# A change to a kernel

A Trainium2 kernel in raw Bass. Each change is traced through the code before it is run; then its result is given, and at the end why.

## The inputs

From the reference program:

~~~python
D_MODEL = 1024
BATCH = 1
SEQ = 256
DEPTH = 2
GRID_W = 64
CTX_LEN = 256
EPS = 1e-6
FOURIER_HEADS = 4
FOURIER_HEAD_DIM = D_MODEL // 8
FOURIER_WIDTH = FOURIER_HEADS * FOURIER_HEAD_DIM
HEAD_DIM = 64
N_Q_HEADS = (D_MODEL // 2) // HEAD_DIM
N_KV_HEADS = 2
GQA_GROUP = N_Q_HEADS // N_KV_HEADS
ATTN_WIDTH = N_Q_HEADS * HEAD_DIM
KV_WIDTH = N_KV_HEADS * HEAD_DIM
Q_END = FOURIER_WIDTH + ATTN_WIDTH
IN_WIDTH = Q_END + 2 * KV_WIDTH
MIX_WIDTH = FOURIER_WIDTH + ATTN_WIDTH
WINDOW = 128
BLOCK = 128
ROPE_THETA = 10000.0
POOL_WINDOWS = (2, 4, 8, 16)
POOL_GROUP = D_MODEL // len(POOL_WINDOWS)
FFN_HIDDEN = ((-(-8 * D_MODEL // 3)) + 255) // 256 * 256
N_EVEN = (DEPTH + 1) // 2
N_ODD = DEPTH // 2
DEPTH_2 = 1
DN_HEADS = 8
DN_HEAD_DIM = 128
DN_W = DN_HEADS * DN_HEAD_DIM
DN_CONV = 4
DN_CHUNK = 64
NSA_HEADS = 16
NSA_GROUPS = 4
NSA_REP = NSA_HEADS // NSA_GROUPS
NSA_HEAD_DIM = 64
NSA_W = NSA_HEADS * NSA_HEAD_DIM
NSA_KV_W = NSA_GROUPS * NSA_HEAD_DIM
NEG = -1e30
def setup_inputs(seed=0):
    out = dict(first_inputs(seed))
    for name, value in second_inputs(seed + 1).items():
        if name != "x":
            out[name + "_2"] = value
    return out
def setup_inputs(seed=0):
    import zlib
    import numpy as np
    out = dict(_drawn_inputs(seed))
    spreads = {}
    factors = {'ctx': 2.927,
     'norm_mix_g': 3.026,
     'attn_sink': 64.0,
     'norm_mix_2': 4.391,
     'dn_out_norm_2': 8.0,
     'nsa_q_norm_2': 8.0,
     'nsa_k_norm_cmp_2': 200.0,
     'nsa_k_norm_slc_2': 92.262,
     'nsa_k_norm_win_2': 34.4,
     'cmp_pos_k_2': 8.0,
     'cmp_pos_v_2': 29.736,
     'norm_mlp_2': 12.586}
    for name, (base, spread) in spreads.items():
        noise = np.random.default_rng([zlib.crc32(name.encode()), seed]).standard_normal(out[name].shape)
        drawn = base * np.exp(spread * noise) if base else spread * noise
        out[name] = __import__('jax').numpy.asarray(drawn.astype(out[name].dtype))
    for name, factor in factors.items():
        out[name] = (out[name] * factor).astype(out[name].dtype)
    return out
~~~

## The kernel

This version passes the check below. Parts that the changes do not touch are left out, as marked.

~~~python
from contextlib import ExitStack
import numpy as np
import concourse.bass as bass
from concourse import mybir
F32 = mybir.dt.float32
F32R = mybir.dt.float32r
ALU = mybir.AluOpType
ACT = mybir.ActivationFunctionType
AX = mybir.AxisListType.X
D = 1024
T = 256
KT = 8
EPS = 1e-6
# ... lines 14 to 25 left out
def weight_plan():
    p = []
    def add(name, n, size=SLOT, split=True, first=0):
        p.extend((name, first + i, size, split) for i in range(n))
# ... lines 30 to 40 left out
    for layer in range(2):
# ... lines 42 to 44 left out
        for j in range(22):
            add(f"w13_{layer}", 1, first=j)
            if ADA_UP[layer](j):
                of, i = next(rows)
                add(f"adaT{of}", 1, split=False, first=i)
        for j in range(11):
            add(f"w2_{layer}", 1, first=j)
            if ADA_DOWN[layer](j):
                of, i = next(rows)
                add(f"adaT{of}", 1, split=False, first=i)
        if layer == 0:
# ... lines 56 to 66 stand in the diff
    add("gn", 8)
    add("gd", 8)
    add("wout2", 4)
    extra.append((len(p) + NSLOT, len(p) + 32, NEXTRA))
    add("up", 16)
    add("down", 16)
    return p, extra
COLS = {}
_at = 0
for _name, _n in [("c", 16), ("ab0", 48), ("ab1", 48), ("nm", 16), ("nf", 16), ("ps", 8), ("fg", 8),
# ... lines 77 to 96 left out
class Mark:
# ... lines 98 to 101 left out
    def up(self, *steps):
        self.n += 1
        for s in steps:
            assert self.value.setdefault(s, self.n) == self.n, s
        return self.sem, 1
    def note(self, step):
        assert self.value.setdefault(step, self.n) == self.n, step
    def now(self):
        return self.sem, self.n
    def at(self, *step):
        step = step[0] if len(step) == 1 else step
        return self.sem, self.value[step] if self.counted else 0
# ... lines 114 to 116 left out
    def wait_ge(self, sem, value):
        if self.seen.get(id(sem), 0) < value:
            self.seen[id(sem)] = value
            self.eng.wait_ge(sem, value)
# ... lines 121 to 129 left out
    def take(self, *until):
        i = self.n % self.count
        self.n += 1
        before, self.until[i] = self.until[i], until
        return i, before
class Flow:
# ... lines 136 to 160 left out
    def used(self, c):
# ... lines 162 to 175 left out
    def take(self, name, ahead=AHEAD):
        n = self.unit
        c, o, size = UNITS[n]
        assert PLAN[c][0] == name, (name, PLAN[c])
        if o == 0:
            assert c == self.chunk, (name, c, self.chunk)
            self.chunk += 1
        self.unit += 1
        new = self.split_to(n)
        for k in range(n + 1, min(n + ahead + 1, len(UNITS))):
            if k >= self.split:
                if self.uheld[k % NUNIT] or not self.may_load(UNITS[k][0]):
                    break
                new += self.split_to(k)
        self.fetch()
        return n, new
    def done(self, n):
        self.uheld[n % NUNIT] = False
# ... lines 194 to 196 left out
PLAN, EXTRA = weight_plan()
NS = NSLOT + NEXTRA
def slots_of_plan():
    slot_of, earlier = [], []
    last = [-1] * NS
# ... lines 202 to 206 left out
        last[m] = c
# ... lines 208 to 224 left out
NORMS = ("mix0", "ctx", "ffn0", "mix1", "ffn1", "fin", "mix2", "mlp2")
# ... lines 226 to 229 left out
def program(nc, a):
    ctx = ExitStack()
    with ctx:
        area = [ctx]
        def sb(name, shape, dt=F32):
            return area[-1].enter_context(nc.sbuf_tensor("sb_" + name, shape, dt))
        def gap(n, size):
            sb(f"gap{n}", [128, size // 4])
        def sem(name):
            return ctx.enter_context(nc.semaphore(name))
# ... lines 240 to 243 left out
        bank = [ctx.enter_context(nc.psum_tensor(f"bank{i}", [128, 512], F32)) for i in range(8)]
        RG, RO, RA = (0, 1, 2), (3, 7), (4, 5, 6)
        RGS, RAS = (0, 1), (2, 4, 5, 6)
        pe, act, dve, pool = Mark(sem("s_pe")), Mark(sem("s_act")), Mark(sem("s_dve")), Mark(sem("s_pool"))
        hi_done, lo_dve = Mark(sem("s_hi")), Mark(sem("s_lo_dve"))
        s_slot = [sem(f"s_slot{i}") for i in range(NS)]
        s_col, s_con0, s_x, s_c, s_ctx, s_con1, s_con2 = [sem(f"s_in{i}") for i in range(7)]
# ... lines 251 to 257 left out
        xh = sb("xh", [128, KT, T], F32R)
        xl = sb("xl", [128, KT, T], F32R)
        sq = sb("sq", [128, KT, T])
        tmp = sb("tmp", [128, 6, T])
        dev = sb("dev", [128, 8, 2])
        mods = sb("mods", [128, 2, 48])
        cmod = sb("cmod", [128, 16])
        scl = sb("scl", [128, 8, 8])
# ... lines 266 to 301 left out
        z8 = sb("z8", [128, 8, T])
# ... lines 303 to 311 left out
        gt = sb("gt", [128, 2, 64])
        beta = sb("beta", [128, 2, 8])
        gg = sb("gg", [128, 2, 8])
        ea = sb("ea", [128, 8])
        gate = sb("gate", [128, 2, 48])
        gw = sb("gw", [128, 2, 2, 8])
        qg = sb("qg", [128, 8])
# ... lines 319 to 367 left out
        def K(name, lo=0, hi=None):
            i, s, e = CON[name]
            return con[i][:, s + lo:(e if hi is None else s + hi)]
        def C(name, lo=0, hi=None):
            s, e = COLS[name]
            return col[:, s + lo:(e if hi is None else s + hi)]
        def columns(ap, n=128):
            return ap.to_broadcast([128, n])
        def flat(ap):
            return ap.rearrange("p a t -> p (a t)")
# ... lines 378 to 384 left out
        def unit_of(n):
            c, o, size = UNITS[n]
            return chunk(c)[:, o:o + size], whi[:, n % NUNIT, 0:size], wlo[:, n % NUNIT, 0:size]
        def lo_done(n):
            return lo_dve.at(n)
        ones, ident = K("ones"), K("ident")
# ... lines 391 to 411 left out
        def ps_of(step):
            return bank[bank_of.get(step, 0)]
        def ta_of(step):
            return tmp[:, act_tmp.get(step, 0), :]
        def tv_of(step):
            return tmp[:, 3 + dve_tmp.get(step, 0), :]
        def tensor_program(te):
            P, F = Waiter(te), Flow()
            turn, until_of = {}, {}
            def take(of, step, *until):
                b = of[turn.get(of, 0) % len(of)]
                turn[of] = turn.get(of, 0) + 1
                for mark, s in until_of.get(b, ()):
                    P.wait_ge(*mark.at(s))
                until_of[b] = until
                bank_of[step] = b
                return bank[b]
            def mm3(out, wh, wl, rh, rl, start, stop, skip=False):
                te.matmul(out, wh, rh, start=start, stop=False, skip_group_check=skip)
                te.matmul(out, wh, rl, start=False, stop=False, skip_group_check=skip)
                return te.matmul(out, wl, rh, start=False, stop=stop, skip_group_check=skip)
            def product(n, rh, rl, ready, out):
                _, hi, lo = unit_of(n)
                P.wait_ge(*lo_done(n))
# ... lines 436 to 445 left out
            def mean_square(norm, k):
                if k == 0:
                    for t in range(2):
                        take(RA, ("ms", norm, t), (act, ("sd", norm)))
                P.wait_ge(*act.at("sq", norm, k))
                for t in range(2):
                    end = te.matmul(ps_of(("ms", norm, t))[:, t:t + 1], sq[:, k, t * 128:(t + 1) * 128], ones[:, 0:1], start=k == 0, stop=k == KT - 1)
                if k == KT - 1:
                    end.then_inc(*pe.up(("ms", norm)))
            idles = iter(range(100))
            def idle(n):
                for _ in range(n):
                    ps = take(RA, ("idle", next(idles)))
                    te.matmul(ps[:, 0:T], ident, con[0][:, 0:T], start=True, stop=True)
            def mean_square_rest(norm):
                ps = take(RA, ("ms", norm, 0), (act, ("sd", norm)))
                bank_of[("ms", norm, 1)] = bank_of[("ms", norm, 0)]
                P.wait_ge(*pool.at("sum", norm, KT - 2))
                for t in range(2):
                    te.matmul(ps[:, t:t + 1], sq[:, 0, t * 128:(t + 1) * 128], ones[:, 0:1], start=t == 0, stop=False, skip_group_check=True)
                idle(2)
                P.wait_ge(*act.at("sq", norm, KT - 1))
# ... lines 468 to 481 stand in the diff
                    te.transpose(ps[:, t * 128:(t + 1) * 128], ident, ident)
            def opening(name, norm, outs, steps):
                us = [F.take(name)[0] for _ in outs]
                for u in us:
                    P.wait_ge(*lo_done(u))
                for k in range(KT):
                    c = slice(k * 128, (k + 1) * 128)
                    P.wait_ge(*act.at("xh", norm, k))
                    for u, (out, clear) in zip(us, outs):
                        _, hi, lo = unit_of(u)
# ... lines 492 to 494 left out
                    for u, (out, _), step in zip(us, outs, steps):
                        _, hi, _ = unit_of(u)
                        end = te.matmul(out, hi[:, c], xl[:, k, :], start=False, stop=k == KT - 1, skip_group_check=True)
                        if k == KT - 1:
                            end.then_inc(*pe.up(step, ("unit", u)))
# ... lines 500 to 559 left out
            _, hi, lo = unit_of(u)
# ... lines 561 to 632 left out
            for j in range(8):
                u, _ = F.take("mixout")
                ps = take(RG, ("mo", j), (dve, ("h", "ffn0", j)))
                product(u, ah, al, "a", ps[:, 0:T]).then_inc(*pe.up(("mo", j), ("unit", u)))
# ... lines 637 to 639 left out
            def swiglu(layer, norm, after):
# ... lines 641 to 645 left out
                for j in range(NH0):
# ... lines 647 to 649 left out
                    for e in range(2 if j else 0):
                        u, _ = F.take(f"w13_{layer}")
                        product(u, xh, xl, norm, ps[:, e * T:(e + 1) * T]).then_inc(*pe.up(("up", layer, j, e), ("unit", u)))
# ... lines 653 to 656 left out
                for j in range(8):
                    ps = take(RG, ("down", layer, j), (dve, ("h", after, j)))
                    for k in range(NH0):
                        if n % 8 == 0:
                            u, _ = F.take(f"w2_{layer}")
                            _, hi, lo = unit_of(u)
                            P.wait_ge(*lo_done(u))
                        P.wait_ge(*dve.at("hid", layer, k))
                        c = slice((n % 8) * 128, (n % 8 + 1) * 128)
                        end = mm3(ps[:, 0:T], hi[:, c], lo[:, c], hh[:, k, :], hl[:, k, :], k == 0, k == NH0 - 1)
                        steps = [("unit", u)] * (n % 8 == 7) + [("down", layer, j)] * (k == NH0 - 1)
                        if steps:
                            end.then_inc(*pe.up(*steps))
                        if n % 8 == 7:
                            F.done(u)
# ... lines 672 to 680 stand in the diff
                    u, _ = F.take("poolw", 1)
                    _, hi, lo = unit_of(u)
                    P.wait_ge(*lo_done(u))
                for t in range(2):
                    ps = take(RG, ("z", g, t), (act, ("z", g, t)))
                    q = slice(t * 128, (t + 1) * 128)
                    for c in range(2):
                        P.wait_ge(*dve.at("mix1", 2 * g + c))
                        o = (g % 2) * 512 + c * T
                        end = mm3(ps[:, 0:T], xh[:, 2 * g + c, q], xl[:, 2 * g + c, q], hi[:, o:o + T], lo[:, o:o + T], c == 0, c == 1)
                    end.then_inc(*pe.up(("z", g, t), ("unit", u)) if g % 2 and t else pe.up(("z", g, t)))
# ... lines 692 to 697 left out
            for j in range(8):
                ps = take(RG, ("pool", j), (dve, ("h", "ffn1", j)))
                for t in range(2):
                    P.wait_ge(*act.at("z", j // 2, t))
                    o = (j // 2 * 2 + t) * T
                    end = te.matmul(ps[:, 0:T], z8[:, j // 2 * 2 + t, (j % 2) * 128:(j % 2 + 1) * 128], w[:, o:o + T], start=t == 0, stop=t == 1)
                end.then_inc(*pe.up(("pool", j)))
            F.used(c_pool)
            pe.note("poolm")
            mean_square_rest("ffn1")
# ... lines 708 to 728 stand in the diff
                for e in range(2):
                    P.wait_ge(*act.at("f1sq", j - 1 + e))
                    end = column_sums(lambda t: hs[:, t, 2 * e:2 * e + 2], sq[:, (j - 1 + e) % 4, :], 0, heads2)
                end.then_inc(*pe.up(("hs", j)))
            def f1_spread(j):
                ps = take(RA, ("hb", j), (dve, ("nq", j)))
# ... lines 735 to 742 left out
            def f1(j):
                u, _ = F.take("f1")
                ps = take(RG, ("f1", j), (act, ("f1", j)))
                product(u, xh, xl, "mix2", ps[:, 0:T]).then_inc(*pe.up(("f1", j), ("unit", u)))
                if j == 6:
                    compressed2(0)
                if j < 12 and j % 2 == 0 and j > 0:
                    f1_squares(j - 1)
                if j < 12 and j % 2 and j > 1:
                    f1_spread(j - 2)
            def hidden(e):
                ps = take(RO, ("hidden", e), (act, ("hidden", e)))
                P.wait_ge(*dve.at("blocks", e))
                for half in range(2):
# ... lines 757 to 763 left out
                    end.then_inc(*pe.up(("cw1", 2 * e + half)))
# ... lines 765 to 839 left out
            def values2(e):
                two = [take(RG, ("vsw", e, t), (act, ("vsw", e, t))) for t in range(2)]
                for k in range(KT):
                    if k % 4 == 0:
                        u, _ = F.take("tm1")
                        _, hi, lo = unit_of(u)
                        P.wait_ge(*lo_done(u))
                    c = slice((k % 4) * T, (k % 4 + 1) * T)
                    for t in range(2):
                        q = slice(t * 128, (t + 1) * 128)
                        end = mm3(two[t][:, 0:T], xh[:, k, q], xl[:, k, q], hi[:, c], lo[:, c], k == 0, k == KT - 1)
# ... lines 851 to 857 stand in the diff
            compressed(0)
            for j in (5, 6, 7):
                f1(j)
            hidden(1)
            f1(8)
            compressed(1)
# ... lines 864 to 1023 left out
            for p2 in range(4):
# ... lines 1025 to 1032 left out
                if p2 == 0:
                    sums = take(RO, "odss", (dve, "odvar"))[:, 0:16].rearrange("p (t n) -> p t n", t=2)
# ... lines 1035 to 1068 left out
            for j in range(8):
                ps = take(RG, ("mdown", j), (dve, ("out", j)))
                for k in range(NH2):
                    if n % 8 == 0:
                        u, _ = F.take("down")
                        _, hi, lo = unit_of(u)
# ... lines 1075 to 1083 left out
        def scalar_program(sc):
            A, F = Waiter(sc), Flow()
            temps = Turns(3)
            def temp(step, *until):
                i, before = temps.take(*until)
                for mark, s in before:
                    A.wait_ge(*mark.at(s))
                act_tmp[step] = i
                return tmp[:, i, :]
            def split(units):
                for n in units:
                    x, hi, _ = unit_of(n)
# ... lines 1096 to 1099 left out
            def weights(name, ahead=AHEAD):
                n, new = F.take(name, ahead)
                split(new)
                F.done(n)
            def square(norm, k, src, landed_, free):
                if k == 0:
                    A.wait_ge(s_con0, 16)
                    sc.activation(warm[:, :], ones[:, 0:1], ACT.Sqrt).then_inc(*act.up())
                    if free:
                        A.wait_ge(*pe.at(free))
                A.wait_ge(*landed_)
                sc.activation(sq[:, k, :], src[:, k, :], ACT.Square).then_inc(*act.up(("sq", norm, k)))
            def deviation(norm):
                d = dev[:, NORMS.index(norm), :]
                A.wait_ge(*pe.at("ms", norm))
                if norm in ("mix0", "ctx", "mix2"):
                    for t in range(2):
                        sc.activation(d[:, t:t + 1], ps_of(("ms", norm, t))[:, t:t + 1], ACT.Sqrt, bias=C("eps"), scale=1.0 / D).then_inc(*act.up(*[("sd", norm)] * t))
                else:
                    sc.activation(d, ps_of(("ms", norm, 0))[:, 0:2], ACT.Sqrt, bias=C("eps"), scale=1.0 / D).then_inc(*act.up(("sd", norm)))
# ... lines 1120 to 1177 left out
            for i in range(N0 + 3):
# ... lines 1179 to 1203 left out
                if 0 <= i - 3 < N0:
                    j, t = PAIRS0[i - 3]
                    if t == 1:
                        A.wait_ge(*pe.at("pv", i - 3))
                        sc.activation(ah[:, 4 + j, :], ps_of(("o", j))[:, 0:T], ACT.Copy).then_inc(*act.up(("ah", 4 + j)))
# ... lines 1209 to 1214 left out
            def swiglu(layer, norm, after, free):
# ... lines 1216 to 1222 left out
                def store(j):
# ... lines 1224 to 1227 left out
                    sc.activation(hh[:, j, :], ta_of(("silu", layer, j)), ACT.Copy).then_inc(*act.up(("hh", layer, j)))
                for j in range(NH0):
# ... lines 1230 to 1232 left out
                    sc.activation(temp(("silu", layer, j), (dve, ("hid", layer, j))), ps_of(("up", layer, j))[:, 0:T], ACT.Silu).then_inc(*act.up(("silu", layer, j)))
# ... lines 1234 to 1238 left out
                n = 0
                for j in range(8):
                    for k in range(NH0):
                        if n % 8 == 0:
                            weights(f"w2_{layer}")
                        if n % 16 == 15 and ADA_DOWN[layer](n // 16):
# ... lines 1245 to 1250 stand in the diff
            for g in range(4):
                if g % 2 == 0:
                    weights("poolw", 1)
                for t in range(2):
                    A.wait_ge(*pe.at("z", g, t))
                    sc.activation(z8[:, 2 * g + t, :], ps_of(("z", g, t))[:, 0:T], ACT.Copy).then_inc(*act.up(("z", g, t)))
            c = F.raw("poolm")
            for j in range(8):
                square("ffn1", j, h, dve.at("h", "ffn1", j), ("ms", "mix1"))
# ... lines 1260 to 1284 stand in the diff
                    A.wait_ge(*pe.at("hb", j - 4))
                sc.activation(flat(hdev[:, j // 2 % 2, :, :]), ps_of(("hs", j))[:, 0:8], ACT.Sqrt, bias=C("eps"), scale=1.0 / 64).then_inc(*act.up(("hsd", j)))
            def f1(j):
                weights("f1")
                if j == 6:
                    compressed2()
                if j < 12 and j % 2 == 0 and j > 0:
                    f1_deviation(j - 1)
                A.wait_ge(*pe.at("f1", j))
                ps = ps_of(("f1", j))[:, 0:T]
                if j >= 12:
                    sc.activation(kcv[:, j - 12, :], ps, ACT.Copy).then_inc(*act.up(("f1", j)))
                    return
                if j < 4:
                    A.wait_ge(*pe.at("ms", "mix2"))
                else:
                    A.wait_ge(*pe.at("hs", (j - 4) // 2 * 2 + 1))
                sc.activation(sq[:, j % 4, :], ps, ACT.Square).then_inc(*act.up(("f1sq", j)))
                dst = nq[:, j, :] if j < 8 else ksw[:, j - 8, :]
                sc.activation(dst, ps, ACT.Copy).then_inc(*act.up(("f1", j)))
            def hidden(e):
                for half in range(2):
                    F.used(F.raw("cw1"))
                A.wait_ge(*pe.at("cw1", 2 * e + 1))
                if e:
                    A.wait_ge(*pe.at("hidT", 0))
                sc.activation(hrow[:, :], ps_of(("hidden", e))[:, 0:128], ACT.Copy).then_inc(*act.up(("hidden", e)))
            def compressed(e):
                A.wait_ge(*dve.at("cubic", e))
                sc.activation(hx[:, 1, :], hx[:, 1, :], ACT.Tanh, scale=float(np.sqrt(2.0 / np.pi))).then_inc(*act.up(("gelu", e)))
            def compressed2():
                A.wait_ge(*pe.at("kcmp"))
                sc.activation(hx[:, 2, :], ps_of("kcmp")[:, 0:60], ACT.Square).then_inc(*act.up("kcsq"))
                A.wait_ge(*dve.at("kcvar"))
                sc.activation(hx[:, 0, :], hx[:, 2, :], ACT.Sqrt).then_inc(*act.up("kcsd"))
            def cmp_scores(t):
                A.wait_ge(*dve.at("cmax", t))
                pv = pcs[:, t, :, 0:15]
                sc.activation(pv, pv, ACT.Exp).then_inc(*act.up(("cexp", t)))
            def cmp_turn(t):
                A.wait_ge(*pe.at("ptc", t))
                sc.activation(ptc[:, :, t, :], ps_of(("ptc", t))[:, :].rearrange("p (g q) -> p g q", g=4), ACT.Copy).then_inc(*act.up(("ptc", t)))
            def attn_head(i):
                if i < N2:
# ... lines 1329 to 1331 left out
                    for u in range(2):
                        for t, (lo, hi) in enumerate(CUTS):
                            p = ss[:, i % 3, u, lo:hi]
                            sc.activation(p, p, ACT.Exp, bias=x[:, 1, u, t:t + 1], scale=slope((2 * aa + u) * 4 + r), accum_out=x[:, 2, u, t:t + 1]).then_inc(*act.up(("nsexp", i, u, t)))
            def attn_tail(i):
                if 0 <= i - 2 < N2:
                    if i - 2 >= 2:
                        A.wait_ge(*pe.at("npv", i - 4))
                    for u in range(2):
                        A.wait_ge(*pe.at("npt", i - 2, u))
                        sc.activation(pt2[:, i % 2, u, :], ps_of(("npt", i - 2, u))[:, 0:384], ACT.Copy).then_inc(*act.up(("npt", i - 2, u)))
                if 0 <= i - 3 < N2:
                    aa, r, e = PAIRS2[i - 3]
                    j = aa * 4 + r
                    if e == 1:
                        A.wait_ge(*pe.at("npv", i - 3))
                        sc.activation(onh[:, j, :], ps_of(("no", j))[:, 0:T], ACT.Copy).then_inc(*act.up(("onh", j)))
            def values2(e):
                weights("tm1")
                weights("tm1")
# ... lines 1352 to 1358 stand in the diff
            compressed(0)
            for j in (5, 6, 7):
                f1(j)
            hidden(1)
            f1(8)
            compressed(1)
# ... lines 1365 to 1378 left out
            def f2_later(s):
                j = F2[s - 2] if 0 <= s - 2 < 24 else -1
                if j >= 16:
# ... lines 1382 to 1384 left out
                    for t in range(2):
                        sc.activation(vtm[:, j - 16, t, :], ps_of(("vt", j))[:, t * 128:(t + 1) * 128], ACT.Copy,
                                      scale=kroot[:, t, j - 16:j - 15]).then_inc(*act.up(*[("vt", j)] * t))
                if s == 11:
                    A.wait_ge(*dve.at("qkv", 15))
                    sc.activation(kroot[:, :, :], ksum[:, :, :], ACT.Sqrt, scale=0.25).then_inc(*act.up("kroot"))
                if 0 <= s - 1 < 24:
                    j = F2[s - 1]
                    src = qk[:, j, :] if j < 16 else sq[:, j % 8, :]
                    A.wait_ge(*dve.at("f2", j))
                    sc.activation(temp(("f2", j), (dve, ("conv", j))), src, ACT.Tanh, scale=0.5).then_inc(*act.up(("f2", j)))
# ... lines 1396 to 1508 left out
        def vector_program(ve):
            V, F = Waiter(ve), Flow()
            temps = Turns(3)
            def temp(step, until):
                i, before = temps.take((dve, until))
                for mark, s in before:
                    V.wait_ge(*mark.at(s))
                dve_tmp[step] = i
                return tmp[:, 3 + i, :]
            def split(units):
                for n in units:
                    x, hi, lo = unit_of(n)
                    V.wait_ge(*hi_done.at(n))
                    ve.tensor_tensor(lo, x, hi.bitcast(F32), ALU.subtract).then_inc(*lo_dve.up(n))
            def weights(name, ahead=AHEAD):
                n, new = F.take(name, ahead)
                split(new)
                F.done(n)
            def inverse_deviation(norm):
                d = dev[:, NORMS.index(norm), :]
                V.wait_ge(*act.at("sd", norm))
                ve.reciprocal(d, d).then_inc(*dve.up(("rs", norm)))
            def apply(norm, src, scale, shift, hi, lo):
                r = ps_of(("spread", norm))[:, 0:T]
                V.wait_ge(*pe.at("spread", norm))
                V.wait_ge(*dve.now())
                for k in range(KT + 1):
                    if k < KT:
                        ve.scalar_tensor_tensor(temp((norm, k), (norm, k)), src[:, k, :], scale[:, k:k + 1], r,
                                                ALU.mult, ALU.mult).then_inc(*dve.up(("r", norm, k), *[("used", norm)] * (k == KT - 1)))
                    if k > 0:
                        V.wait_ge(*act.at("xh", norm, k - 1))
                        x, y = tv_of((norm, k - 1)), hi[:, k - 1, :].bitcast(F32)
                        if shift is not None:
                            ve.scalar_tensor_tensor(lo[:, k - 1, :], x, shift[:, k - 1:k], y, ALU.add, ALU.subtract).then_inc(*dve.up((norm, k - 1)))
                        else:
                            ve.tensor_tensor(lo[:, k - 1, :], x, y, ALU.subtract).then_inc(*dve.up((norm, k - 1)))
# ... lines 1546 to 1563 left out
            for i in range(4):
# ... lines 1565 to 1567 left out
                for u in range(2):
                    jj = 8 + 2 * i + u
                    x = chunk(c)[:, u * 1024:(u + 1) * 1024]
                    bias = C("ab0", jj, jj + 1)
# ... lines 1572 to 1680 left out
                    ve.tensor_tensor(r, r, ps_of(("up", layer, j))[:, T:2 * T], ALU.mult).then_inc(*dve.up(("prod", layer, j)))
# ... lines 1682 to 1700 left out
            V.wait_ge(*dve.now())
            scaled(3, C("nm", 8, 16), mods[:, 1, 8:16])
            ve.tensor_tensor(gcol[:, :], mods[:, 1, 16:24], C("ps"), ALU.mult).then_inc(*dve.up("gcol"))
            scaled(4, C("nf", 8, 16), mods[:, 1, 32:40])
            inverse_deviation("mix1")
            apply("mix1", h, scl[:, 3, :], mods[:, 1, 0:8], xh, xl)
            for g in range(0, 4, 2):
                weights("poolw", 1)
            c = F.raw("poolm")
            for j in range(8):
                V.wait_ge(*dve.at("gcol"))
                residual("ffn1", j, "pool", gcol[:, j:j + 1])
# ... lines 1713 to 1751 stand in the diff
                ve.reciprocal(d, d).then_inc(*dve.up(("hrs", j)))
            def unit_rms(j):
                V.wait_ge(*pe.at("hb", j))
                for e, i in enumerate((j - 1, j)):
                    d = nq[:, i, :] if i < 8 else ksw[:, i - 8, :]
                    gain = qg[:, i:i + 1] if i < 8 else C("kns") if i < 10 else C("knw")
                    V.wait_ge(*act.at("f1", i))
                    ve.scalar_tensor_tensor(d, d, gain, ps_of(("hb", j))[:, e * T:(e + 1) * T], ALU.mult, ALU.mult).then_inc(*dve.up(("nq", i)))
            def f1(j):
                weights("f1")
                if j < 12 and j % 2 and j > 1:
                    f1_inverse(j - 2)
                if j < 12 and j % 2 == 0 and j > 2:
                    unit_rms(j - 3)
                if j == 6:
                    compressed_keys()
                if j == 10:
                    compressed_values()
            def blocks(e):
# ... lines 1771 to 1773 left out
                if e:
                    V.wait_ge(*pe.at("cw1", 1))
                for u in range(2):
                    p = slice(64 * u, 64 * u + 64)
                    for aa in range(2):
                        for lh in range(2):
                            src = kcv[p, 2 * e + aa, 16 * lh:16 * lh + 240].rearrange("p (c l) -> p l c", l=16)
                            pb = pos[p, 16 * lh:16 * lh + 16].unsqueeze(2).to_broadcast([64, 16, 15])
                            o = 30 * u + 15 * aa
                            ve.tensor_tensor(bk[p, 16 * lh:16 * lh + 16, o:o + 15], src, pb, ALU.add).then_inc(*dve.up(*[("blocks", e)] * ((u, aa, lh) == (1, 1, 1))))
# ... lines 1784 to 1820 left out
            def cmp_scores(t):
# ... lines 1822 to 1824 left out
                for u in range(2):
                    bias = K("cbias", (t * 2 + u) * 120, (t * 2 + u + 1) * 120)
# ... lines 1827 to 1836 left out
            def cmp_weigh(t):
# ... lines 1838 to 1847 left out
                if t == 0:
                    V.wait_ge(*dve.now())
                    ve.tensor_scalar(cst[:, 2, :], cst[:, 2, :], K("valid"), None, ALU.mult).then_inc(*dve.up())
                V.wait_ge(*dve.now())
                ve.tensor_tensor(pv, pv, cst[:, 2, :].unsqueeze(2).to_broadcast([128, 16, 15]), ALU.mult).then_inc(*dve.up(("pc", t)))
            def ns_scores(i):
# ... lines 1854 to 1862 left out
                V.wait_ge(*dve.now())
                n = i // 2
                ve.tensor_tensor(x[:, 1, :, :], x[:, 0, :, :], K("nslope", 2 * n, 2 * n + 2).unsqueeze(2).to_broadcast([128, 2, 2]), ALU.mult).then_inc(*dve.up(("nsneg", i)))
            def ns_weigh(i):
# ... lines 1867 to 1869 left out
                ve.reciprocal(x[:, 3, :, :], x[:, 2, :, :]).then_inc(*dve.up())
                V.wait_ge(*dve.now())
# ... lines 1872 to 1875 left out
                if i < N2:
                    ns_scores(i)
            def attn_tail(i):
                if 0 <= i - 3 < N2:
                    aa, r, e = PAIRS2[i - 3]
                    j = aa * 4 + r
# ... lines 1882 to 1893 stand in the diff
            f1(4)
            compressed(0)
            for j in (5, 6, 7):
                f1(j)
            for half in range(2):
                F.used(F.raw("cw1"))
# ... lines 1900 to 2011 left out
                ve.tensor_tensor(XY[:, n, 0, :, :], id64, blocks4(ps_of(("first", n))), ALU.subtract).then_inc(*dve.up(("X", 0, n)))
# ... lines 2013 to 2089 left out
            def store(j):
# ... lines 2091 to 2094 left out
                ve.tensor_tensor(hl2[:, j, :], ta_of(("relu", j)), hh2[:, j, :].bitcast(F32), ALU.subtract).then_inc(*dve.up(("mhid", j)))
# ... lines 2096 to 2108 left out
        def gpsimd_program(gp):
            G = Waiter(gp)
            def regions(before):
                G.wait_ge(*pe.at(before))
                G.wait_ge(*act.at(before))
                G.wait_ge(*dve.at(before))
            def sums(norm):
                for k in range(1, KT - 1):
                    G.wait_ge(*act.at("sq", norm, k))
                    if k > 1:
                        G.wait_ge(*pool.at("sum", norm, k - 1))
                    gp.tensor_tensor(sq[:, 0, :], sq[:, 0, :], sq[:, k, :], ALU.add).then_inc(*pool.up(("sum", norm, k)))
            for i in range(N0):
                total = st[:, 64 + 2 * i:66 + 2 * i].unsqueeze(2).to_broadcast([128, 2, 128])
                G.wait_ge(*dve.at("w", i))
                if i == 0:
                    G.wait_ge(*dve.at("ctx", 7))
# ... lines 2126 to 2133 stand in the diff
            gp.memset(pcs[:, :, :, :], 0.0).then_inc(*pool.up("pcs"))
            pool.note("f1")
            regions("f1")
            for i in range(N2):
                x = nst[:, i % 4, 3, :, :].rearrange("p u t -> p (u t)").unsqueeze(2).to_broadcast([128, 4, 128])
                G.wait_ge(*dve.at("nw", i))
                if i > 1:
                    G.wait_ge(*pe.at("npt", i - 2, 1))
                gp.tensor_tensor(dg2[:, i % 2, :, :], ident.unsqueeze(1).to_broadcast([128, 4, 128]), x, ALU.mult).then_inc(*pool.up(("dg2", i)))
            pool.note("f2")
            regions("f2")
            def decay(hd):
                G.wait_ge(*act.at("decay", hd))
                gp.tensor_tensor(Ebuf[:, hd % 2, :], Ebuf[:, hd % 2, :], K("mge"), ALU.mult).then_inc(*pool.up(("E", hd)))
            def level_mask(lv, n):
                msk = K("lev", lv * 64, lv * 64 + 64).unsqueeze(1).to_broadcast([128, 4, 64])
                G.wait_ge(*dve.at("W", 2 * n + 1))
                if lv == 1:
                    G.wait_ge(*pe.at("first", n))
                    G.wait_ge(*dve.at("Y", 0, n))
                if lv > 1:
                    G.wait_ge(*pe.at("lup", lv - 1, n))
                gp.tensor_tensor(four(Wl, n), four(Wb, n)[:, :, 0:64], msk, ALU.mult).then_inc(*pool.up(("mask", lv, n)))
            G.wait_ge(s_con2, 16)
# ... lines 2158 to 2166 left out
            G.wait_ge(*pool.now())
            gp.memset(Ys[64:128, :, 0:64], 0.0).then_inc(*pool.up("zeros"))
            pool.note("delta")
            sums("mlp2")
        def sync_program(sp):
            S = Waiter(sp)
            def consumed(c):
                name, i, _, split = PLAN[c]
# ... lines 2175 to 2206 left out
        for walk, _ in engines:
# ... lines 2208 to 2284 left out
    end = np.arange(15) * 16 + 31
# ... lines 2286 to 2305 left out
    sc = 1.0 / np.sqrt(256.0 * 128)
    cn, sn = np.cos(a2) * sc, -np.sin(a2) * sc
    return np.concatenate([np.cos(a1), np.sin(a1), cn[:128], cn[128:], sn[:128], sn[128:]], 1).astype(np.float32)
def pool_tables():
    out = np.zeros((4, 128, 2, 256), np.float32)
    t = np.arange(256)
    for g, w in enumerate((2, 4, 8, 16)):
        lo, hi = np.clip(t - w // 2, 0, 256), np.clip(t + w // 2, 0, 256)
# ... lines 2314 to 2398 left out
~~~

## The check

Each version is built for the chip and then run in the instruction-level simulator with its race detector on. The run must end, and the outputs must be finite and agree with the reference within bounds. A version can fail by a data race, a semaphore race, a deadlock, NaN or inf, wrong values, a read of memory that it has not written, or a refusal by the build. The simulator fills memory that was never written with NaN and refuses most reads of bytes that still belong to an earlier tile. The race detector takes semaphore waits and drains, with what follows from them, as order. Queue order serves between TensorE's matmuls and transposes, except in the row-tile case below; on another engine it does not order a compute instruction's write after an earlier compute instruction's read, whatever the distance. It also counts as data races, when nothing orders them, two engines on one PSUM bank and 32-partition quadrant, reads included; two matmuls from different row tiles of one tiling mode into one bank and quadrant; and two Pool instructions in which different Q7 cores both read or both write the same 16 partitions, the cores being counted from each operand's start partition. A wait on an engine's compute instruction covers its earlier compute instructions. Most reads of SBUF or PSUM bytes last written under another tensor's name are refused, padding included.

## Change 1, to the kernel above

~~~diff
--- before.py
+++ after.py
@@ -56,11 +56,12 @@
             add("poolw", 1)
             add("poolm", 1, split=False)
     extra.append((start, len(p), NEXTRA))
-    add("tm0", 1, 512)
-    for i, n in ((0, 4), (4, 2), (6, 2)):
+    for i, n in ((0, 2), (2, 2), (4, 2), (6, 2)):
         add("f1", n, first=i)
-        if i < 6:
-            add("cw1", 2, split=False, first=i // 2)
+        if i == 0:
+            add("tm0", 1, 512)
+        elif i < 6:
+            add("cw1", 2, split=False, first=i - 2)
     add("tm1", 2)
     add("f2", 12)
     add("f3", 4)
@@ -468,14 +469,31 @@
                 for t in range(2):
                     end = te.matmul(ps[:, t:t + 1], sq[:, KT - 1, t * 128:(t + 1) * 128], ones[:, 0:1], start=False, stop=True, skip_group_check=True)
                 end.then_inc(*pe.up(("ms", norm)))
-            def spread(norm):
+            def mean_squares_last():
+                banks = [take(RA, ("ms", norm, 0), (dve, "finvar")) for norm in ("fin", "mix2")]
+                def part(i, k, src, first, last):
+                    for t in range(2):
+                        end = te.matmul(banks[i][:, t:t + 1], src[:, k, t * 128:(t + 1) * 128], ones[:, 0:1],
+                                        start=first and t == 0, stop=last, skip_group_check=True)
+                    return end
+                P.wait_ge(*pool.at("sum", "fin", KT - 2))
+                part(0, 0, sq, True, False)
+                P.wait_ge(*pool.at("sum", "mix2", KT - 2))
+                part(1, 0, z8, True, False)
+                idle(1)
+                P.wait_ge(*act.at("sq", "fin", KT - 1))
+                part(0, KT - 1, sq, False, True).then_inc(*pe.up(("ms", "fin")))
+                P.wait_ge(*act.at("sq", "mix2", KT - 1))
+                part(1, KT - 1, z8, False, True).then_inc(*pe.up(("ms", "mix2")))
+                idle(1)
+            def spread(norm, slot=None):
                 ps = take(RO, ("spread", norm), (dve, ("used", norm)))
-                idle(2 * (norm not in ("mix0", "ctx")))
+                idle(2 * (norm not in ("mix0", "ctx", "fin")))
                 P.wait_ge(*dve.at("rs", norm))
                 for t in range(2):
-                    end = te.matmul(ps[:, t * 128:(t + 1) * 128], columns(dev[:, NORMS.index(norm), t:t + 1]), ident, start=True, stop=True)
+                    end = te.matmul(ps[:, t * 128:(t + 1) * 128], columns(dev[:, NORMS.index(norm) if slot is None else slot, t:t + 1]), ident, start=True, stop=True)
                 end.then_inc(*pe.up(("spread", norm)))
-                idle(2 * (norm not in ("mix0", "ctx")))
+                idle(2 * (norm not in ("mix0", "ctx", "fin")))
             def pace():
                 ps = take(RA, ("idle", next(idles)))
                 for t in range(2):
@@ -672,9 +690,13 @@
                             if n % 16 == 15 and ADA_DOWN[layer](n // 16):
                                 ada_later()
                         n += 1
-                mean_square_rest(after)
+                if layer == 0:
+                    mean_square_rest(after)
+                else:
+                    mean_squares_last()
                 pe.note(("hid", layer))
-                spread(after)
+                if layer == 0:
+                    spread(after)
             swiglu(0, "ffn0", "mix1")
             for g in range(4):
                 if g % 2 == 0:
@@ -708,21 +730,23 @@
             spread("ffn1")
             swiglu(1, "ffn1", "fin")
             pe.note("block1")
-            for k in range(KT):
-                mean_square("mix2", k)
-            spread("mix2")
-            u, _ = F.take("tm0")
-            _, hi, lo = unit_of(u)
-            P.wait_ge(*lo_done(u))
-            for t in range(2):
-                ps = take(RG, ("gt", t), (dve, ("gt", t)))
-                q = slice(t * 128, (t + 1) * 128)
+            spread("mix2", 0)
+            def gates():
+                u, _ = F.take("tm0")
+                _, hi, lo = unit_of(u)
+                P.wait_ge(*lo_done(u))
+                ps = take(RG, "gtT", (act, "gtT"))[0:64, 0:T]
                 for k in range(KT):
-                    P.wait_ge(*dve.at("mix2", k))
                     c = slice(k * 64, (k + 1) * 64)
-                    end = mm3(ps[:, 0:64], xh[:, k, q], xl[:, k, q], hi[:, c], lo[:, c], k == 0, k == KT - 1)
-                end.then_inc(*pe.up(("gt", t), ("unit", u)) if t else pe.up(("gt", t)))
-            F.done(u)
+                    end = mm3(ps, hi[:, c], lo[:, c], xh[:, k, :], xl[:, k, :], k == 0, k == KT - 1)
+                end.then_inc(*pe.up("gtT", ("unit", u)))
+                F.done(u)
+            def gates_turned():
+                ps = take(RA, "gt", (dve, "gt"))
+                P.wait_ge(*act.at("gtT"))
+                for t in range(2):
+                    end = te.transpose(ps[:, t * 64:(t + 1) * 64], ta_of("gtT")[0:64, t * 128:(t + 1) * 128], ident[0:64, 0:64])
+                end.then_inc(*pe.up("gt"))
             def f1_squares(j):
                 ps = take(RA, ("hs", j), (act, ("hsd", j)))
                 hs = ps[:, 0:8].rearrange("p (t c) -> p t c", t=2)
@@ -851,7 +875,15 @@
                     if k % 4 == 3:
                         end.then_inc(*pe.up(("unit", u), ("vsw", e)) if k == 7 else pe.up(("unit", u)))
                         F.done(u)
-            for j in (12, 13, 14, 15, 0, 1, 2, 3):
+            kv = [take(RG, ("f1", j), (act, ("f1", j)))[:, 0:T] for j in (12, 13)]
+            opening("f1", "mix2", [(ps, True) for ps in kv], [("f1", j) for j in (12, 13)])
+            spread("fin")
+            for j in (14, 15):
+                f1(j)
+            gates()
+            f1(0)
+            gates_turned()
+            for j in (1, 2, 3):
                 f1(j)
             hidden(0)
             f1(4)
@@ -1245,6 +1277,9 @@
                             ada_later()
                         n += 1
                     square(after, j, h, dve.at("h", after, j), ("ms", norm))
+                    if layer == 1:
+                        A.wait_ge(*pe.at("poolm"))
+                        sc.activation(z8[:, j, :], h[:, j, :], ACT.Square, scale=C("fg")[:, j:j + 1]).then_inc(*act.up(("sq", "mix2", j)))
             swiglu(0, "ffn0", "mix1", "layer0")
             deviation("mix1")
             upper("mix1", mods[:, 1, 0:8], xh, ("x", "ffn0"))
@@ -1260,25 +1295,31 @@
             F.used(c)
             swiglu(1, "ffn1", "fin", ("x", "mix1"))
             act.note("block1")
-            deviation("fin")
-            for k in range(KT):
-                square("mix2", k, h, dve.at("h", "mix2", k), ("ms", "fin"))
-            deviation("mix2")
+            d = dev[:, 5:7, :]
+            A.wait_ge(*dve.at("fina"))
+            sc.activation(d[:, 0, :], d[:, 0, :], ACT.Sqrt).then_inc(*act.up())
+            A.wait_ge(*dve.at("finvar"))
+            sc.activation(d[:, 1, :], d[:, 1, :], ACT.Sqrt, bias=C("eps"), scale=1.0 / D).then_inc(*act.up("finsd"))
             upper("mix2", None, xh, ("x", "ffn1"))
             A.wait_ge(*pe.at("block1"))
             A.wait_ge(*dve.at("block1"))
             sc.dma_start(con[2][:, :], a["con2"]).then_inc(s_con2, 16)
-            weights("tm0")
-            A.wait_ge(*dve.at("gt", 1))
-            sc.activation(beta[:, :, :], gt[:, :, 0:8], ACT.Tanh, scale=0.5).then_inc(*act.up("beta"))
-            sc.activation(gate[:, :, :], gt[:, :, 16:64], ACT.Tanh, scale=0.5).then_inc(*act.up("gate"))
-            A.wait_ge(*dve.at("dt"))
-            sc.activation(gw[:, 0, :, :], gt[:, :, 8:16], ACT.Abs).then_inc(*act.up())
-            A.wait_ge(*act.now())
-            sc.activation(gw[:, 0, :, :], gw[:, 0, :, :], ACT.Exp, scale=-1.0).then_inc(*act.up("dtexp"))
-            sc.activation(ea[:, :], C("alog"), ACT.Exp).then_inc(*act.up("ea"))
-            A.wait_ge(*dve.at("dt1"))
-            sc.activation(gw[:, 1, :, :], gw[:, 1, :, :], ACT.Ln).then_inc(*act.up("dtln"))
+            def gates():
+                weights("tm0")
+                A.wait_ge(*pe.at("gtT"))
+                sc.activation(temp("gtT", (pe, "gt"))[0:64, :], ps_of("gtT")[0:64, 0:T], ACT.Copy).then_inc(*act.up("gtT"))
+            def gates2():
+                A.wait_ge(*dve.at("gt"))
+                sc.activation(beta[:, :, :], gt[:, :, 0:8], ACT.Tanh, scale=0.5).then_inc(*act.up("beta"))
+                sc.activation(gate[:, :, :], gt[:, :, 16:64], ACT.Tanh, scale=0.5).then_inc(*act.up("gate"))
+                A.wait_ge(*dve.at("dt"))
+                sc.activation(gw[:, 0, :, :], gt[:, :, 8:16], ACT.Abs).then_inc(*act.up())
+                A.wait_ge(*act.now())
+                sc.activation(gw[:, 0, :, :], gw[:, 0, :, :], ACT.Exp, scale=-1.0).then_inc(*act.up("dtexp"))
+                sc.activation(ea[:, :], C("alog"), ACT.Exp).then_inc(*act.up("ea"))
+            def gates3():
+                A.wait_ge(*dve.at("dt1"))
+                sc.activation(gw[:, 1, :, :], gw[:, 1, :, :], ACT.Ln).then_inc(*act.up("dtln"))
             def f1_deviation(j):
                 A.wait_ge(*pe.at("hs", j))
                 if j > 3:
@@ -1352,7 +1393,14 @@
                 A.wait_ge(*pe.at("vsw", e))
                 for t in range(2):
                     sc.activation(vsw[:, e, t, :], ps_of(("vsw", e, t))[:, 0:T], ACT.Copy).then_inc(*act.up(("vsw", e, t)))
-            for j in (12, 13, 14, 15, 0, 1, 2, 3):
+            for j in (12, 13, 14, 15):
+                f1(j)
+            gates()
+            f1(0)
+            gates2()
+            f1(1)
+            gates3()
+            for j in (2, 3):
                 f1(j)
             hidden(0)
             f1(4)
@@ -1713,39 +1761,51 @@
             F.used(c)
             swiglu(1, "ffn1", "fin", 4)
             dve.note("block1")
-            inverse_deviation("fin")
-            V.wait_ge(*pe.at("spread", "fin"))
-            for k in range(KT):
-                ve.scalar_tensor_tensor(h[:, k, :], h[:, k, :], C("fg")[:, k:k + 1], ps_of(("spread", "fin"))[:, 0:T],
-                                        ALU.mult, ALU.mult).then_inc(*dve.up(("h", "mix2", k), *[("used", "fin")] * (k == KT - 1)))
-            inverse_deviation("mix2")
-            apply("mix2", h, C("nm2"), None, xh, xl)
+            ve.tensor_tensor(scl[:, 5, :], C("fg"), C("nm2"), ALU.mult).then_inc(*dve.up())
+            da, db, ra = dev[:, 5, :], dev[:, 6, :], dev[:, 7, :]
+            V.wait_ge(*pe.at("ms", "fin"))
+            ve.tensor_scalar(da, ps_of(("ms", "fin", 0))[:, 0:2], 1.0 / D, EPS, ALU.mult, ALU.add).then_inc(*dve.up())
+            V.wait_ge(*dve.now())
+            ve.reciprocal(ra, da).then_inc(*dve.up("fina"))
+            V.wait_ge(*dve.now())
+            V.wait_ge(*pe.at("ms", "mix2"))
+            ve.tensor_tensor(db, ps_of(("ms", "mix2", 0))[:, 0:2], ra, ALU.mult).then_inc(*dve.up("finvar"))
+            V.wait_ge(*act.at("finsd"))
+            ve.reciprocal(flat(dev[:, 5:7, :]), flat(dev[:, 5:7, :])).then_inc(*dve.up(("rs", "fin")))
+            V.wait_ge(*dve.now())
+            ve.tensor_tensor(dev[:, 0, :], da, db, ALU.mult).then_inc(*dve.up(("rs", "mix2")))
+            apply("mix2", h, scl[:, 5, :], None, xh, xl)
             V.wait_ge(*pe.at("block1"))
             V.wait_ge(*act.at("block1"))
-            weights("tm0")
-            for t in range(2):
-                V.wait_ge(*pe.at("gt", t))
-                ve.tensor_copy(gt[:, t, :], ps_of(("gt", t))[:, 0:64]).then_inc(*dve.up(("gt", t)))
-            V.wait_ge(*act.at("beta"))
-            ve.tensor_scalar(beta[:, :, :], beta[:, :, :], 1.0, 0.5, ALU.add, ALU.mult).then_inc(*dve.up("beta"))
-            V.wait_ge(*act.at("gate"))
-            ve.tensor_scalar(gate[:, :, :], gate[:, :, :], 1.0, 0.5, ALU.add, ALU.mult).then_inc(*dve.up("gate"))
-            V.wait_ge(*dve.at("gt", 1))
-            ve.tensor_tensor(gt[:, 0, 8:16], gt[:, 0, 8:16], C("dtb"), ALU.add).then_inc(*dve.up())
-            ve.tensor_tensor(gt[:, 1, 8:16], gt[:, 1, 8:16], C("dtb"), ALU.add).then_inc(*dve.up("dt"))
-            V.wait_ge(*act.at("dtexp"))
-            ve.tensor_scalar(gw[:, 1, :, :], gw[:, 0, :, :], 1.0, None, ALU.add).then_inc(*dve.up("dt1"))
-            V.wait_ge(*dve.at("dt"))
-            ve.tensor_scalar(gg[:, :, :], gt[:, :, 8:16], 0.0, None, ALU.max).then_inc(*dve.up())
-            V.wait_ge(*act.at("dtln"))
-            V.wait_ge(*dve.now())
-            ve.tensor_tensor(gg[:, :, :], gg[:, :, :], gw[:, 1, :, :], ALU.add).then_inc(*dve.up())
-            V.wait_ge(*act.at("ea"))
-            V.wait_ge(*dve.now())
-            for t in range(2):
-                ve.scalar_tensor_tensor(gg[:, t, :], gg[:, t, :], -1.0, ea[:, :], ALU.mult, ALU.mult).then_inc(*dve.up(("gg", t)))
-            V.wait_ge(s_con2, 16)
-            ve.tensor_scalar(qg[:, :], K("invs"), C("qn"), None, ALU.mult).then_inc(*dve.up("qg"))
+            def residual_normed(k):
+                V.wait_ge(*pe.at("spread", "fin"))
+                ve.scalar_tensor_tensor(h[:, k, :], h[:, k, :], C("fg")[:, k:k + 1], ps_of(("spread", "fin"))[:, 0:T],
+                                        ALU.mult, ALU.mult).then_inc(*dve.up(*[("used", "fin")] * (k == KT - 1)))
+            def gates():
+                V.wait_ge(*pe.at("gt"))
+                ve.tensor_copy(gt[:, :, :], ps_of("gt")[:, 0:128].rearrange("p (t c) -> p t c", t=2)).then_inc(*dve.up("gt"))
+                V.wait_ge(*dve.now())
+                ve.tensor_tensor(gt[:, 0, 8:16], gt[:, 0, 8:16], C("dtb"), ALU.add).then_inc(*dve.up())
+                ve.tensor_tensor(gt[:, 1, 8:16], gt[:, 1, 8:16], C("dtb"), ALU.add).then_inc(*dve.up("dt"))
+                V.wait_ge(s_con2, 16)
+                ve.tensor_scalar(qg[:, :], K("invs"), C("qn"), None, ALU.mult).then_inc(*dve.up("qg"))
+            def gates2():
+                V.wait_ge(*act.at("beta"))
+                ve.tensor_scalar(beta[:, :, :], beta[:, :, :], 1.0, 0.5, ALU.add, ALU.mult).then_inc(*dve.up("beta"))
+                V.wait_ge(*act.at("gate"))
+                ve.tensor_scalar(gate[:, :, :], gate[:, :, :], 1.0, 0.5, ALU.add, ALU.mult).then_inc(*dve.up("gate"))
+                V.wait_ge(*act.at("dtexp"))
+                ve.tensor_scalar(gw[:, 1, :, :], gw[:, 0, :, :], 1.0, None, ALU.add).then_inc(*dve.up("dt1"))
+                V.wait_ge(*dve.at("dt"))
+                ve.tensor_scalar(gg[:, :, :], gt[:, :, 8:16], 0.0, None, ALU.max).then_inc(*dve.up("dtmax"))
+            def gates3():
+                V.wait_ge(*act.at("dtln"))
+                V.wait_ge(*dve.at("dtmax"))
+                ve.tensor_tensor(gg[:, :, :], gg[:, :, :], gw[:, 1, :, :], ALU.add).then_inc(*dve.up())
+                V.wait_ge(*act.at("ea"))
+                V.wait_ge(*dve.now())
+                for t in range(2):
+                    ve.scalar_tensor_tensor(gg[:, t, :], gg[:, t, :], -1.0, ea[:, :], ALU.mult, ALU.mult).then_inc(*dve.up(("gg", t)))
             def f1_inverse(j):
                 d = flat(hdev[:, j // 2 % 2, :, :])
                 V.wait_ge(*act.at("hsd", j))
@@ -1882,12 +1942,20 @@
                     if e == 1:
                         V.wait_ge(*act.at("onh", j))
                         ve.tensor_tensor(onl[:, j, :], ps_of(("no", j))[:, 0:T], onh[:, j, :].bitcast(F32), ALU.subtract).then_inc(*dve.up(("on", j)))
-            V.wait_ge(*dve.at("qg"))
             for j in (12, 13, 14, 15):
                 f1(j)
+                residual_normed(2 * (j - 12))
+                residual_normed(2 * (j - 12) + 1)
+            weights("tm0")
+            f1(0)
+            gates()
+            f1(1)
+            gates2()
             blocks(0)
-            for j in (0, 1, 2, 3):
-                f1(j)
+            f1(2)
+            gates3()
+            f1(3)
+            V.wait_ge(*dve.at("qg"))
             for half in range(2):
                 F.used(F.raw("cw1"))
             blocks(1)
@@ -2126,8 +2194,14 @@
                 if i > 1:
                     G.wait_ge(*pe.at("pt", i - 2, 1))
                 gp.tensor_tensor(dg0[:, i % 2, :, :], ident.unsqueeze(1).to_broadcast([128, 2, 128]), total, ALU.mult).then_inc(*pool.up(("dg0", i)))
-            for norm in ("ffn0", "mix1", "ffn1", "fin"):
+            for norm in ("ffn0", "mix1", "ffn1"):
                 sums(norm)
+            for k in range(1, KT - 1):
+                for norm, src in (("fin", sq), ("mix2", z8)):
+                    G.wait_ge(*act.at("sq", norm, k))
+                    if k > 1:
+                        G.wait_ge(*pool.at("sum", norm, k - 1))
+                    gp.tensor_tensor(src[:, 0, :], src[:, 0, :], src[:, k, :], ALU.add).then_inc(*pool.up(("sum", norm, k)))
             regions("block1")
             gp.memset(hvx[:, :, :, :], 0.0).then_inc(*pool.up("hvx"))
             gp.memset(bk[:, :, :], 0.0).then_inc(*pool.up("bk"))
~~~

### Trace

1. Hunks in order.
- H1, plan: `f1` chunks 0,1; `tm0`; `f1` 2,3; `cw1` first=0; `f1` 4,5; `cw1` first=2; `f1` 6,7.
- H2, PE: new `mean_squares_last` takes two RA banks with until `(dve, "finvar")`, reads `sq`, `z8`, and calls `idle(1)` twice. `spread` gains `slot` and drops its idles for "fin".
- H3, PE: layer 1 calls `mean_squares_last`; `spread(after)` only for layer 0.
- H4, PE: `spread("mix2", 0)` reads `dev[:, 0]`; `gates` writes an RG bank `[0:64, 0:T]`; `gates_turned` transposes `ta_of("gtT")` into an RA bank.
- H5, PE order: `opening` for 12, 13; `spread("fin")`; 14, 15; `gates`; 0; `gates_turned`; 1 to 3.
- H6, ACT: Square of `h` with scale `fg` into `z8`.
- H7, ACT: two Sqrt on `dev[:, 5:7]`, waits "fina" and "finvar"; `gates`, `gates2`, `gates3`.
- H8, ACT order of those.
- H9, DVE: `scl[:, 5]`, `da`, `db`, `ra`, `dev[:, 0]`, `residual_normed`, three gate parts.
- H10, DVE order.
- H11, Pool: interleaved sums of `sq` and `z8`.

2. Plan against takes. The `cw1` indices were `i // 2` = 0, 2; now `i - 2` for i = 2, 4 gives 0, 2. All three engines take f1 12, 13, 14, 15, then `tm0`. If a chunk holds two units, the plan puts 4 units before `tm0`, then 4 (j 0 to 3) before `cw1`, as taken. The old plan had 4 chunks for 8 calls before `cw1`, which agrees with two per chunk. Whether `opening` ends with `F.done` is in lines left out.

3. RA rotation in `mean_squares_last`. RA = (4, 5, 6), three banks. Call the first bank taken a.
- `("ms","fin",0)` takes a; `until_of[a] = (dve,"finvar")`.
- `("ms","mix2",0)` takes b; same until.
- The first `idle(1)` takes c and overwrites only c.
- The second `idle(1)` takes a again and runs `P.wait_ge(*dve.at("finvar"))` first.

Does PE overwrite a before DVE reads it? DVE reads a in the `tensor_scalar` into `da`, which precedes "finvar", and a wait covers earlier instructions. Is there a cycle? "finvar" needs `pe ("ms","fin")` and `pe ("ms","mix2")`, both incremented before this idle. No cycle.

4. PSUM flags. In each bank `start=first and t == 0` is set only on column 0. The Trainium skill, "PSUM — Partial Sum Buffer", states that groups sharing a bank may use `first_mm` on the first matmul only, in disjoint columns, and later ones overwrite where bits are clear. Column 1 overwrites, then both columns accumulate for k = 7. The idle's `start=True` hits bank c, which holds neither group.

5. Bank a has a new kind of reader. DVE reads a, then b. ACT no longer reads either: its Sqrt reads `dev`. PE writes b (`part(1, 7)`) while DVE reads a, which is a different bank. The following idles in `spread("mix2")` take b (until "finvar", already seen), c, a and b. No two engines meet on one bank here.

6. `z8` rewrite. The last reader is the `("pool", j)` matmul; `pe.note("poolm")` follows the increment of `("pool", 7)`, and ACT waits on it. The earlier writer was ACT itself, and those writes precede the pool matmuls through `act.at("z", ...)`. Pool at k = 1 waits `act ("sq","mix2",1)`, which covers slot 0; k = 6 waits sum 5. PE waits sum 6, then square 7. `z8` is declared at line 302, apart from `gt` at 312; the area boundaries are left out, so overlap of `z8` with live buffers cannot be summed. The name itself is unchanged, and every slot is written before its read.

7. `dev` chain. NORMS gives fin = 5, mix2 = 6, mlp2 = 7.
- DVE writes `da` = ms/D + eps, waits `dve.now()`, reads it for `ra`, marks "fina".
- ACT waits "fina" and roots `da` in place, after DVE's read.
- DVE waits `now`, writes `db` = Σ(h·fg)² · `ra`.
- ACT waits "finvar", roots `db`/D + eps, marks "finsd", which covers the first root.
- DVE inverts both, waits `now`, writes `dev[:, 0]`.

The value is 1/rms(h) times 1/rms of the final-normed h, and `scl[:, 5]` = fg·nm2, so `apply` gives the old product. The PE read of `dev[:, 0]` for mix0 lies far before `pe ("ms","fin")`. Slot 7 is later written by ACT after `pe ("ms","mlp2")`, long after "finvar". Any other user of `scl[:, 5]` is in lines left out; its read in `apply` follows several `dve.now()` waits.

8. `residual_normed` writes `h[:, k]` on DVE. Is the write ordered after `apply`'s earlier read of `h[:, k]` on the same engine? It waits `pe ("spread","fin")`. That matmul follows `opening`, whose `xl` matmuls need DVE's lower parts; lines 492 to 494 are left out, where that wait would stand. Independently, `opening` waits `act ("xh","mix2",7)`, which is built from the DVE temp of k = 7, so all reads of `h` precede. ACT's squares of `h` precede that mark too. The RO bank of "fin" differs from that of "mix2", since RO = (3, 7) alternates, and its own until was met in the earlier `swiglu`.

9. RG order. 12, 13, 14 take three banks; 15 waits `act ("f1",12)`; "gtT" waits `("f1",13)`; f1(0) waits `("f1",14)`; f1(1) waits `("f1",15)`; f1(2) waits `act "gtT"`. ACT serves 12 to 15, `gates`, 0 in that order. `xh` and `xl` were already waited for in `opening`.

10. `tmp` slot for "gtT". `temp` waits on the slot's prior until. The next reuse waits `pe "gt"`. The Copy writes partitions 0 to 63, 256 columns, and the transposes read exactly `[0:64, 0:256]`. The output is `[128, 64]` fp32 with `ident[0:64, 0:64]`. The contraction covers 64 partitions, a smaller tile than its neighbours. Both transposes start at partition 0, so they share one row tile. The RA take carries its own waits, and the next reuse waits `dve "gt"`. The matmul with M = 64 and a float32r slice of 64 columns writes from partition 0, a legal tile position.

11. Gate cycle. ACT `gates2` waits DVE "gt" and "dt"; these need PE "gt", which needs only ACT "gtT" and f1(0). DVE `gates2` waits "dtexp"; ACT `gates3` waits "dt1" after ACT f1(1), which needs PE f1(1), whose lower split DVE issues in `f1(1)` or earlier. DVE `blocks(0)` needs `kcv` from ACT 12 to 15, already past. DVE `gates3` waits "dtln". ACT f1(2) waits `("hs",1)`, whose squares came from ACT f1(0) and f1(1). PE f1(3) spreads after DVE `f1_inverse(1)` in `f1(3)`. No cycle appears. `qg` is first read in `unit_rms(1)` at f1(4), after `V.wait_ge(*dve.at("qg"))`.

12. Removed waits. ACT's `sq` writes at j < 4 still wait `pe ("ms","mix2")`, which follows the last PE read of `sq`. The mark `("h","mix2",k)` is gone with its reader. Later readers of `h` are in lines left out.

13. Forecast. No printed line yields a fault. The riskiest new access is the second idle's overwrite of bank a, closed by the until `(dve, "finvar")`; next is the in-place write of `h`, closed by `pe.at("spread","fin")`. The version should pass, with the remaining risk in slot loading and area layout left out.

Verdict before the run: it passes the check (chance of passing: 66 in 100).

### Result

The version passed the check. It also gave the right result on a Trainium2 chip.

## Why change 1 passed

A near version failed with a data race:

~~~text
PsumBankConflict: PSUM bank conflict (core 0): DVE READ(bank4) and the earlier PE WRITE(bank4) both use PSUM bank 4, partitions 0-31, and nothing orders them: the earlier instruction is PE instruction #4058 and engine DVE is only synchronized with PE instructions through #4056.
Prior Instruction I-4913 :  PE Matmult out=[dt.float32@bank4_set+3:[[512, 128], [1, 1]]] in=[dt.float32@sb_con0_set:[[384, 128], [1, 1]], dt.float32@sb_z8_set+1920:[[2048, 128], [1, 128]]] start_tensor_calc=False stop_tensor_calc=True tile_size=(128, 128) tile_position=(0, 0)  update:S[s_pe]++1
[cut]
~~~

From that version to this one:

~~~diff
--- before.py
+++ after.py
@@ -471,8 +471,8 @@
                 end.then_inc(*pe.up(("ms", norm)))
             def mean_squares_last():
-                ps = take(RA, ("ms", "fin", 0), (dve, "finvar"))
+                banks = [take(RA, ("ms", norm, 0), (dve, "finvar")) for norm in ("fin", "mix2")]
                 def part(i, k, src, first, last):
                     for t in range(2):
-                        end = te.matmul(ps[:, 2 * i + t:2 * i + t + 1], src[:, k, t * 128:(t + 1) * 128], ones[:, 0:1],
+                        end = te.matmul(banks[i][:, t:t + 1], src[:, k, t * 128:(t + 1) * 128], ones[:, 0:1],
                                         start=first and t == 0, stop=last, skip_group_check=True)
                     return end
@@ -480,5 +480,5 @@
                 part(0, 0, sq, True, False)
                 P.wait_ge(*pool.at("sum", "mix2", KT - 2))
-                part(1, 0, z8, False, False)
+                part(1, 0, z8, True, False)
                 idle(1)
                 P.wait_ge(*act.at("sq", "fin", KT - 1))
@@ -1763,13 +1763,12 @@
             dve.note("block1")
             ve.tensor_tensor(scl[:, 5, :], C("fg"), C("nm2"), ALU.mult).then_inc(*dve.up())
-            sums = ps_of(("ms", "fin", 0))
             da, db, ra = dev[:, 5, :], dev[:, 6, :], dev[:, 7, :]
             V.wait_ge(*pe.at("ms", "fin"))
-            ve.tensor_scalar(da, sums[:, 0:2], 1.0 / D, EPS, ALU.mult, ALU.add).then_inc(*dve.up())
+            ve.tensor_scalar(da, ps_of(("ms", "fin", 0))[:, 0:2], 1.0 / D, EPS, ALU.mult, ALU.add).then_inc(*dve.up())
             V.wait_ge(*dve.now())
             ve.reciprocal(ra, da).then_inc(*dve.up("fina"))
             V.wait_ge(*dve.now())
             V.wait_ge(*pe.at("ms", "mix2"))
-            ve.tensor_tensor(db, sums[:, 2:4], ra, ALU.mult).then_inc(*dve.up("finvar"))
+            ve.tensor_tensor(db, ps_of(("ms", "mix2", 0))[:, 0:2], ra, ALU.mult).then_inc(*dve.up("finvar"))
             V.wait_ge(*act.at("finsd"))
             ve.reciprocal(flat(dev[:, 5:7, :]), flat(dev[:, 5:7, :])).then_inc(*dve.up(("rs", "fin")))
~~~

The tightest place is `mean_squares_last`. DVE reads the "fin" sums after `V.wait_ge(*pe.at("ms", "fin"))`, and PE then still issues `part(1, KT - 1, z8, False, True)` for "mix2". The line that keeps this right is `banks = [take(RA, ("ms", norm, 0), (dve, "finvar")) for norm in ("fin", "mix2")]`. It gives each norm its own bank, each group opened by `start=True`.

In the near version one `ps` held both, in columns `2 * i + t`. The message names PE #4058, a write to `bank4_set+3` from `sb_z8_set+1920`. Column 3 is i = 1, t = 1, and 1920 = 7·256 + 128 is k = 7, t = 1: the last "mix2" matmul. DVE is synchronized through #4056, likely the `("ms", "fin")` matmul, so the reader is likely the `tensor_scalar` on `sums[:, 0:2]`.

The rule is in the message and in the Trainium skill, "PSUM — Partial Sum Buffer": two engines on one bank and quadrant collide even at disjoint columns, raising `PSUM_COLLISION` with wrong reads. The two agree. In the original kernel, `mean_square_rest` also packs two columns into one bank, but its reader waits for the bank's last matmul. The near version on a chip: not run.

The trace in hindsight. The forecast was right. Step 5 decided it: "PE writes b (`part(1, 7)`) while DVE reads a, which is a different bank." Steps 3 and 4 supplied the rotation and the flags. Step 13 ranked the second `idle(1)` and the write of `h` as riskiest and omitted the two-bank split, which is where the near version failed. Steps 2, 6, 7, 8 and 12 rested on left-out lines; step 2 inferred two units per chunk. The pass settles those doubts for the check: `F.done` in `opening`, overlap of `z8`, other users of `scl[:, 5]`, later readers of `h`.

To carry over. When a change merges several matmul sums into PSUM and another engine reads one of them early, check that every matmul issued after the awaited mark writes a different bank or quadrant, or first waits for that read; disjoint columns do not protect the read.
